# A change to a kernel

A Trainium2 kernel in raw Bass. Each change is traced through the code before it is run; then its result is given, and at the end why.

## The inputs

From the reference program:

~~~python
D_MODEL = 1024
BATCH = 1
SEQ = 1024
DEPTH = 1
DEC_BATCH = 1
DEC_SEQ = 32
PAST_LEN = 1024
CHUNK = 64
N_HEADS = 16
N_KV_HEADS = 4
HEAD_DIM = 64
GROUP = N_HEADS // N_KV_HEADS
WINDOW = 128
N_BACK_CHUNKS = WINDOW // CHUNK
D_ATTN = N_HEADS * HEAD_DIM
D_KV = N_KV_HEADS * HEAD_DIM
D_LRU = D_MODEL
N_LRU_BLOCKS = 16
LRU_BLOCK = D_LRU // N_LRU_BLOCKS
LRU_C = 8.0
LRU_CONV_W = 4
D_FF = 3 * D_MODEL
FFN_CONV_W = 3
N_BRANCH = 2
D_IN = 2 * D_LRU + D_ATTN + 2 * D_KV + N_BRANCH * D_MODEL
IN_SPLITS = [D_LRU, 2 * D_LRU, 2 * D_LRU + D_ATTN, 2 * D_LRU + D_ATTN + D_KV, 2 * D_LRU + D_ATTN + 2 * D_KV]
EPS = 1e-6
NEG = -1e30
kernel_name = "hawk_swa_sink_convffn_stream"
~~~

The reference program's inputs, by name, type and shape:

~~~text
x_prompt: float32 [1, 1024, 1024]
x_sample: float32 [1, 32, 1024]
state_lru_conv: float32 [1, 1, 3, 1024]
state_lru_h: float32 [1, 1, 1024]
cache_k: float32 [1, 1, 128, 4, 64]
cache_v: float32 [1, 1, 128, 4, 64]
state_ffn_conv: float32 [1, 1, 2, 3072]
g_mix: float32 [1, 1024]
w_in: float32 [1, 1024, 5632]
b_gate: float32 [1, 2048]
w_lru_conv: float32 [1, 4, 1024]
b_lru_conv: float32 [1, 1024]
w_lru_a: float32 [1, 16, 64, 64]
b_lru_a: float32 [1, 1024]
w_lru_i: float32 [1, 16, 64, 64]
b_lru_i: float32 [1, 1024]
lru_lambda: float32 [1, 1024]
g_q: float32 [1, 64]
g_k: float32 [1, 64]
attn_sink: float32 [1, 16]
w_br_lru: float32 [1, 1024, 1024]
w_br_attn: float32 [1, 1024, 1024]
w_out: float32 [1, 1024, 1024]
g_ffn: float32 [1, 1024]
w_up: float32 [1, 1024, 6144]
w_ffn_conv: float32 [1, 3, 3072]
b_ffn_conv: float32 [1, 3072]
w_down: float32 [1, 3072, 1024]
~~~

## The kernel

This version passes the check below. Parts that the changes do not touch are left out, as marked.

~~~python
from contextlib import ExitStack
import concourse.bass as bass
import numpy as np
from concourse import mybir
F32 = mybir.dt.float32
F32R = mybir.dt.float32r
ACT = mybir.ActivationFunctionType
ALU = mybir.AluOpType
AXX = mybir.AxisListType.X
P = 128
DM, SEQ, DSEQ, PAD = 1024, 1024, 32, 4
NKV, HD, CHUNK, WIN = 4, 64, 64, 128
DFF = 3 * DM
KT = DM // P
# ... lines 15 to 17 left out
CHUNKS = [(0, 354), (354, 354), (708, 352)]
# ... lines 19 to 28 left out
PAIR_F = PAIR_O + KT // 2
FFN_PARTS = FT // KT
PAIRS_PER_PART = KT + KT // 2
NPAIR = PAIR_F + FFN_PARTS * PAIRS_PER_PART
NSLOT = 2 * NPAIR
def out_before(p):
    return 3 * (p if p <= PAIR_V else p - 1)
# ... lines 36 to 59 left out
class Count:
    def __init__(self, sem):
        self.sem, self.n, self.turns = sem, 0, []
    def inc(self, ins):
        ins.then_inc(self.sem, 1)
# ... lines 65 to 76 left out
def build(nc, xT, W, wab, vecs, mats, kc, vc, yT, o_lconv, o_h, o_fconv, o_kp, o_ks, o_vp, o_vs):
    ctx = ExitStack()
    with ctx:
        def sem(name):
            return ctx.enter_context(nc.semaphore(name))
        base = [(nc.sbuf_base + 63) // 64 * 64]
        end = nc.sbuf_usable_end
        def place(name, shape, dt, at=None):
            size = 4 * int(np.prod(shape[1:]))
            if at is None:
                at = base[0]
# ... lines 88 to 90 left out
        def sb(name, shape, dt=F32, at=None):
            return place(name, shape, dt, at)[0]
        FULL = [P, KT, T]
        x_hi, _ = place("x_hi", FULL, F32R)
        x_lo, _ = place("x_lo", FULL, F32R)
# ... lines 96 to 98 left out
        resid = sb("resid", FULL, F32, at_c)
        sqsum = sb("sqsum", FULL, F32, at_d)
        h_hi = sb("h_hi", FULL, F32R, at_d)
        h_lo = sb("h_lo", FULL, F32R, at_e)
        act_hi, act_lo = x_hi, x_lo
# ... lines 104 to 110 left out
        pt = sb("pt", [P, 2, 4 * P], F32, at_e + 6 * T * 4)
        kout = sb("kout", [P, 2, WIN + DSEQ], F32, at_e + (5 * T * 4 + 31) // 32 * 32)
        w_raw, w_hi, w_lo = [], [], []
        for s in range(2):
            r, at = place(f"w_raw{s}", [P, DM], F32)
            w_raw.append(r)
            w_lo.append(sb(f"w_lo{s}", [P, DM], F32R, at))
            w_hi.append(sb(f"w_hi{s}", [P, DM], F32R))
        vec = sb("vec", [P, NVEC])
        mat = sb("mat", [P, 3, P])
        ident, ones, bones = mat[:, 0, :], mat[:, 1, :], mat[:, 2, :]
        halfb = sb("halfb", [P, 4 * KT])
        lamc = sb("lamc", [P, 2, KT])
        lam_t = sb("lam_t", [P, 5, KT])
        st_lconv = sb("st_lconv", [P, KT, 2, LRU_HIST])
        st_h = sb("st_h", [P, KT, 2])
        st_fconv = sb("st_fconv", [P, FT, 2, FFN_HIST])
        negsink = sb("negsink", [P, 12])
        epsc = sb("epsc", [P, 2])
        warm = sb("warm", [P, 1])
        tr = base[0]
        gates_bytes = 3 * 1440
        GG = [sb(f"GG{i}", [P, 354], F32, tr + 1440 * i) for i in range(3)]
        U = sb("U", [P, LRU_HIST + T], F32, tr)
        base[0] += gates_bytes
        FA = sb("FA", [P, T])
        FI = sb("FI", [P, T])
        FS = sb("FS", [P, T])
        XC = [sb(f"XC{i}", [P, 354]) for i in range(3)]
        wabs = sb("wabs", [P, 2, P])
        at = [tr]
        def ta(name, shape):
            size = 4 * int(np.prod(shape[1:]))
            t = sb(name, shape, F32, at[0])
            at[0] += (size + 31) // 32 * 32
            assert at[0] <= end
# ... lines 147 to 150 left out
        prS = ta("prS", [P, 2, 2 * P])
        kcs = ta("kcs", [P, 2, WIN])
        vcs = ta("vcs", [P, 2 * P])
        rq = ta("rq", [P, 2, 2, 2 * NC + 2])
        nrq = ta("nrq", [P, 2, 2, 2 * NC + 2])
        small = [ta(f"small{i}", [P, 6, 4]) for i in range(2)]
        at = [tr]
        GB = ta("GB", [P, FFN_HIST + T])
        GC = [ta(f"GC{i}", [P, 354]) for i in range(3)]
        GV = [ta(f"GV{i}", [P, 354]) for i in range(3)]
        at = [tr]
# ... lines 162 to 170 stand in the diff
        def V(name, i=0, n=1):
            a, _ = VEC[name]
            return vec[:, a + i:a + i + n]
        def VD(name, i, n=1):
            a, _ = VEC[name]
            return vec[:, bass.ds(i + a, n)]
        def row(t, k, c0, cn):
            if isinstance(k, int):
                return t[:, k, c0:c0 + cn]
            return t[:, bass.ds(k, 1), c0:c0 + cn].rearrange("p a n -> p (a n)")
# ... lines 181 to 187 stand in the diff
        s_cache = sem("cache_loaded")
        s_xres = [sem(f"residual_x_loaded{k}") for k in range(2)]
        s_wab = sem("lru_gate_weights_loaded")
        wx_loaded, wy_loaded = sem("wx_loaded"), sem("wy_loaded")
        wx_ready, wy_ready = sem("wx_ready"), sem("wy_ready")
        w_hi_done = sem("w_hi_done")
        x_done, y_done = sem("x_done"), sem("y_done")
        x_act, y_act = sem("x_freed_by_act"), sem("y_freed_by_act")
        x_dve, y_dve = sem("x_freed_by_dve"), sem("y_freed_by_dve")
        act_c, dve_c = sem("act_chain"), sem("dve_chain")
        s_eps, s_exp_lam, s_lamc = sem("eps_set"), sem("exp_lambda"), sem("lambda_ready")
        n_sq, n_acc, n_ps, n_rt, n_dg, n_bc, n_f32, n_hi, n_lo = (
            sem(f"norm_{x}") for x in ("squares", "summed", "psum", "root", "diagonals", "broadcast", "f32", "hi", "lo"))
        n_rbc = sem("norm_factor_copied")
        m2_hi, m2_lo = sem("sum_of_branches_hi"), sem("sum_of_branches_lo")
        f_act = sem("ffn_gated")
        h_ps, h_rt, h_rdy = (sem(f"heads_norm_{x}") for x in ("psum", "root", "ready"))
        a_sink = sem("att_sink_less_top")
        v_done, v_free = sem("v_done"), sem("v_freed")
        a_kc, a_qs, a_qrt, a_S, a_stat, a_exp, a_nrm, a_T, a_ev, a_O, a_hi, a_lo = (
            sem(f"att_{x}") for x in ("cached_k_scaled", "q_sums", "q_roots", "scores", "stats", "exp", "normalised", "transposed",
                                      "p_copied", "out", "hi", "lo"))
        r_fix, r_x0, r_xc, r_ps, r_tanh, r_in, r_sqa, r_om, r_root, r_h, r_z, r_hi, r_lo = (
            sem(f"lru_{x}") for x in ("history", "x0", "xc", "psum", "tanh", "inputs", "a_squared", "one_minus_a2", "root", "h",
                                      "z", "hi", "lo"))
        m_mrg, m_hi, m_lo = sem("merged"), sem("merged_hi"), sem("merged_lo")
        f_fix, f_c0, f_conv, f_gelu, f_hi, f_lo = (
            sem(f"ffn_{x}") for x in ("history", "c0", "conv", "gelu", "hi", "lo"))
        s_out = sem("outputs_stored")
        s_own = [sem(f"own_{x}") for x in ("pool", "pe", "act")]
# ... lines 218 to 242 left out
        SUMS_BANK, SUMS_COL = (6, 3), (0, 2 * P)
# ... lines 244 to 252 left out
        def fill_of(g):
            if g < Q1_BLOCKS:
                p0, first, n = PAIR_Q1, sum(Q1_STEPS[:g]), Q1_STEPS[g]
            elif g < BLOCKS - 1:
# ... lines 257 to 261 left out
            for i in range(first, first + n):
                c = chunk_of(p0, i // KT)
                if not work or work[-1][0] != c:
                    work.append((c, []))
                work[-1][1].append(i % KT)
            return work
        def filled_in(g):
            return [c for c, ks in fill_of(g) if ks[-1] == KT - 1]
        LAST_CHUNKS = [chunk_of(PAIR_G, c) for c in range(3 * G_TILES + 1, 3 * KT)]
        @block.sync
        def _(sp):
            sp.dma_start(vec[:, :], vecs).then_inc(s_vec, 16)
            sp.dma_start(w_raw[0][:, :], W[0]).then_inc(wx_loaded, 16)
            for n, (c0, cn) in enumerate(CHUNKS):
                for h in range(2):
                    kk = slice(h * KT // 2, (h + 1) * KT // 2)
                    sp.dma_start(resid[:, kk, c0:c0 + cn], xT[kk, :, c0:c0 + cn].rearrange("k p n -> p k n")).then_inc(s_x[2 * n + h], 16)
# ... lines 279 to 285 stand in the diff
            sp.wait_ge(r_lo, START + 3 * KT)
            sp.dma_start(o_lconv, st_lconv[:, :, :, :]).then_inc(s_out, 16)
            sp.dma_start(o_h, st_h[:, :, :]).then_inc(s_out, 16)
            sp.wait_ge(f_lo, 3 * FT)
            sp.dma_start(o_fconv, st_fconv[:, :, :, :]).then_inc(s_out, 16)
            for k in range(KT):
                sp.wait_ge(x_dve if k % 2 == 0 else y_dve, (X_END if k % 2 == 0 else Y_END) - 3 * (KT // 2 - 1 - k // 2))
                sp.dma_start(yT[k], resid[:, k, :]).then_inc(s_out, 16)
            sp.wait_ge(s_out, 16 * (6 + 3 + KT))
        @block.gpsimd
        def _(pool):
            def split(p, slots=(0, 1)):
                for s in slots:
                    loaded, ready = ((wx_loaded, wx_ready), (wy_loaded, wy_ready))[s]
                    pool.wait_ge(loaded, p * 16 + 16)
                    if not isinstance(p, int):
                        pool.sem_inc(s_own[0], 1)
                    nc.gpsimd.tensor_scalar(w_hi[s][:, :], w_raw[s][:, :], 1.0, 0.0, ALU.mult, ALU.add).then_inc(w_hi_done, 1)
                    pool.wait_ge(w_hi_done, p * 2 + (s + 1))
                    nc.gpsimd.tensor_tensor(w_lo[s][:, :], w_raw[s][:, :], w_hi[s][:, :].bitcast(F32), ALU.subtract).then_inc(ready, 1)
# ... lines 306 to 323 stand in the diff
            def tile(s, i, p0, hi, lo, free=None, freed=None, before=None, after=None):
                pe.wait_ge(wx_ready if s == 0 else wy_ready, i + (p0 + 1))
                for n, (c0, cn) in enumerate(CHUNKS):
                    if free is not None:
                        pe.wait_ge(free, freed + (n - 2))
                    chunk(s, n, hi, lo, None if before is None else lambda k: before(n, k))
                    if after is not None:
                        after(n)
            def loop_tiles(p0, trips, hix, lox, hiy, loy, fx, x0, fy, y0):
                with pe.Fori(0, trips) as i:
                    tile(0, i, p0, hix, lox, fx, i * 3 + x0)
                    tile(1, i, p0, hiy, loy, fy, i * 3 + y0)
            def last_row(sem_, value):
                def before(n, k):
                    if k == KT - 1:
                        pe.wait_ge(sem_, value + (n + 1))
                return before
            def norm_sums(n):
                pe.wait_ge(n_acc, START + n + 1)
                if n:
                    pe.wait_ge(n_dg, n)
                for b, (_, off) in enumerate(NORM_BLOCKS[3 * n:3 * n + 3]):
                    c0, at = CHUNKS[n][0] + off, 6 * n + 2 * b
                    last = nc.tensor.matmul(bank[6][:, at:at + 2], nacc[:, c0:c0 + P], ones[:, 0:2], start=True, stop=True)
                last.then_inc(n_ps, 1)
            def norm_spread(n):
                pe.wait_ge(n_dg, n + 1)
                if n:
                    pe.wait_ge(n_rbc, n)
                for b, (_, off) in enumerate(NORM_BLOCKS[3 * n:3 * n + 3]):
                    last = nc.tensor.matmul(bank[7][:, off:off + P], ones, dg[:, 3 * n + b, :], start=True, stop=True)
                last.then_inc(n_bc, 1)
            def unscaled(s, n, beside=None):
                def before(k):
                    if s == 0:
                        pe.wait_ge(x_rlo, KT * n + k + 1)
                    if beside is not None:
                        beside(k)
                chunk(s, n, x_hi, x_lo, before)
            pe.wait_ge(s_zero, 1)
# ... lines 364 to 372 left out
            def v_half(tt, s):
                t0 = tt * P if tt < SEQ // P else T - P
                to = bank[tt % 6]
                for k in range(4 * s, 4 * s + 4):
                    for j, (w, x) in enumerate(((w_hi, x_hi), (w_hi, x_lo), (w_lo, x_hi))):
                        last = nc.tensor.matmul(to[:, 0:2 * P], x[:, k, t0:t0 + P], w[s][:, (k % 4) * 2 * P:(k % 4 + 1) * 2 * P],
                                                start=(k == 0 and j == 0), stop=(k == KT - 1 and j == 2))
                return last
            def query_sums(a, b):
                for u in range(units_of(b)):
                    t0 = SMP if b == NC else b * CHUNK + u * DSEQ
                    sq = q_sq[a][:, t0:t0 + DSEQ, :].rearrange("p t r -> p (t r)")
                    at = SUMS_COL[a] + 2 * (2 * b + u)
                    last = nc.tensor.matmul(bank[SUMS_BANK[a]][:, at:at + 2], sq, bones[:, 0:P:HD], start=True, stop=True)
                if b == NC:
                    last.then_inc(a_qs, 1)
            def scores(g):
# ... lines 390 to 396 left out
                lo = max(0, b - 2) * CHUNK
                for u in range(units_of(b)):
                    for e in range(2):
                        rows = slice(64 * e, 64 * e + 64)
                        q = queries(q_rows[a], e, b, u)
                        if b == NC:
                            nc.tensor.matmul(bank[4 + e][:, 0:DSEQ], q, kG[a][rows, SMP:T], start=True, stop=True)
                            last = nc.tensor.matmul(bank[4 + e][:, DSEQ:DSEQ + WIN], q, kcs[rows, a, :], start=True, stop=True)
                        else:
                            n = keys_of(b)[1]
                            last = nc.tensor.matmul(bank[4 + e][:, u * 192:u * 192 + n], q, kG[a][rows, lo:lo + n], start=True, stop=True)
                last.then_inc(a_S, 1)
            def transposes(g):
# ... lines 410 to 413 left out
                for i, (c0, kn, _) in enumerate(groups_of(b)):
                    for v in range(2 * units_of(b)):
                        last = nc.tensor.transpose(bank[6 + i][0:kn, v * P:v * P + P], pr_of(b)[:, v, c0:c0 + kn], ident)
                last.then_inc(a_T, 1)
            def product(g):
# ... lines 419 to 424 left out
                for e in range(2):
                    ch = slice(a * P + 64 * e, a * P + 64 * e + 64)
                    for i, (_, kn, m) in enumerate(groups):
                        v = vcs[0:kn, ch] if m is None else vtok[0:kn, m, ch]
                        last = nc.tensor.matmul(bank[3][64 * e:64 * e + 64, 0:n], v, pt[0:kn, i, e * n:e * n + n],
                                                start=(i == 0), stop=(i == len(groups) - 1))
                last.then_inc(a_O, 1)
            def beside(s, p, n, ks):
                if ks[0] == 0:
                    if n == 0:
                        pe.wait_ge(wx_ready if s == 0 else wy_ready, p + 1)
                    if s == 1:
                        pe.wait_ge(x_act, out_before(p) + n + 1)
                    elif p == PAIR_Q1:
                        pe.wait_ge(v_free, 7 + n)
                    else:
                        pe.wait_ge(y_act, out_before(p) + n - 2)
                chunk(s, n, x_hi, x_lo, to=n, ks=ks)
            def fill(work):
                for (s, p, n), ks in work:
                    beside(s, p, n, ks)
            pe.wait_ge(wx_ready, 1)
            unscaled(0, 0)
            pe.wait_ge(wy_ready, 1)
            unscaled(1, 0)
            unscaled(0, 1)
            unscaled(0, 2)
# ... lines 452 to 463 stand in the diff
                    key_sum(0, 1)
                elif (n, k) == (1, 0):
                    key_sum(0, 2)
# ... lines 467 to 477 stand in the diff
            for tt in range(6):
                pe.wait_ge(*((x_act, out_before(2) + tt + 1) if tt < 3 else (y_act, out_before(2) + tt - 2)))
                v_half(tt, 0)
            pe.wait_ge(wy_ready, PAIR_V + 1)
            for tt in range(3):
                v_half(tt, 1).then_inc(v_done, 1)
            pe.wait_ge(h_rt, 6)
            for tt in range(6, 9):
                pe.wait_ge(v_free, tt - 5)
                v_half(tt, 0).then_inc(x_done, 1)
                if tt == 6:
# ... lines 489 to 493 left out
            v_half(6, 1).then_inc(y_done, 1)
            pe.wait_ge(v_free, 6)
            scores(0)
            for tt in range(7, 9):
                v_half(tt, 1).then_inc(y_done, 1)
            (s, p, n), ks = fill_of(0)[0]
            beside(s, p, n, ks[:6])
            scores(1)
            transposes(0)
            beside(s, p, n, ks[6:])
            fill(fill_of(0)[1:])
            for g in range(1, BLOCKS):
# ... lines 506 to 509 left out
                if g in SUMS_AT:
                    pe.wait_ge(x_act, out_before(PAIR_G))
                    pe.wait_ge(y_act, out_before(PAIR_G))
# ... lines 513 to 522 left out
            tile(0, 0, PAIR_B, c_hi, d_lo, y_act, out_before(PAIR_B))
            tile(1, 0, PAIR_B, c_hi, d_lo)
            loop_tiles(PAIR_B + 1, KT // 2 - 1, c_hi, d_lo, c_hi, d_lo, x_dve, X_DVE["B"] + 3, y_dve, Y_DVE["B"] + 3)
            def gated(p0, stage, between=None, second=None, before=None):
                xa, ya, xd = X_ACT[stage], Y_ACT[stage], X_DVE[stage]
                tile(0, 0, p0, x_hi, x_lo, x_act, xa)
                if between is not None:
                    between()
                tile(1, 0, p0, x_hi, x_lo, y_act, ya, before=second)
                pe.wait_ge(x_act, xa + 3)
                if before is not None:
                    pe.wait_ge(r_lo, START + 3 * (KT - 1))
                tile(0, 0, p0 + 1, c_hi, d_lo, before=before)
                tile(1, 0, p0 + 1, x_hi, x_lo, y_act, ya + 3)
                with pe.Fori(0, KT - 3) as i:
                    tile(0, i, p0 + 2, c_hi, d_lo, x_dve, i * 3 + (xd + 3))
                    tile(1, i, p0 + 2, x_hi, x_lo, y_act, i * 3 + (ya + 6))
                tile(0, 0, p0 + KT - 1, c_hi, d_lo, x_dve, xd + 3 * (KT - 2))
                tile(1, 0, p0 + KT - 1, c_hi, d_lo, y_act, ya + 3 * (KT - 1))
# ... lines 542 to 547 left out
            tile(0, 0, PAIR_R, x_hi, x_lo, x_dve, X_DVE["G0"])
# ... lines 549 to 565 left out
            def second_norm(n, k):
                if k == KT - 1:
                    pe.wait_ge(m2_lo, 3 * (KT - 1) + n + 1)
                if (n, k) == (0, KT - 1):
                    pe.wait_ge(n_acc, START + 3 + 3 * KT)
                    for m, (c0, _) in enumerate(CHUNKS):
                        for b, (_, off) in enumerate(NORM_BLOCKS[3 * m:3 * m + 3]):
                            at = 2 * (3 * m + b)
                            last = nc.tensor.matmul(bank[6][:, at:at + 2], nacc[:, c0 + off:c0 + off + P], ones[:, 0:2], start=True, stop=True)
                    last.then_inc(n_ps, 1)
                elif n == 2 and k in (0, KT // 2):
                    second_spread(k // (KT // 2))
            def second_spread(m):
# ... lines 579 to 581 left out
                for b, (_, off) in enumerate(NORM_BLOCKS[3 * m:3 * m + 3]):
                    last = nc.tensor.matmul(bank[7 - m % 2][:, off:off + P], ones, dg[:, 3 * m + b, :], start=True, stop=True)
                last.then_inc(n_bc, 1)
            def up(f, j, before=None, second=None):
                pair = f * PAIRS_PER_PART + j
                tile(0, pair, PAIR_F, h_hi, h_lo, x_dve, f * (UP + DOWN) + j * 3 + X_DVE["F"], before=before)
                tile(1, pair, PAIR_F, h_hi, h_lo, y_dve, f * (UP + DOWN) + j * 3 + Y_DVE["F"], before=second)
            def down(f):
                pe.wait_ge(f_lo, f * (3 * KT) + 3 * (KT - 1))
                pe.sem_inc(s_own[1], 1)
                with pe.Fori(0, KT // 2) as j:
                    pair = f * PAIRS_PER_PART + j
                    tile(0, pair, PAIR_F + KT, act_hi, act_lo, x_dve, f * (UP + DOWN) + j * 3 + (X_DVE["F"] + UP),
                         before=last_row(f_lo, f * (3 * KT) + 3 * (KT - 1)))
# ... lines 596 to 598 left out
            with pe.Fori(0, KT - 1) as j:
                up(0, j + 1)
            down(0)
            with pe.Fori(0, FFN_PARTS - 1) as i:
                f = i + 1
                with pe.Fori(0, KT) as j:
# ... lines 605 to 607 left out
        def _(act):
            A = nc.scalar.activation
            def wait(sem_, value):
                act.wait_ge(sem_, value)
                act.sem_inc(s_own[2], 1)
            def norm_root(n):
                act.wait_ge(n_ps, n + 1)
                A(nst[:, 0, 6 * n:6 * n + 6], bank[6][:, 6 * n:6 * n + 6], ACT.Sqrt, bias=epsc[:, 0:1], scale=1.0 / DM).then_inc(n_rt, 1)
            def norm_copy(n):
                c0, cn = CHUNKS[n]
                act.wait_ge(n_bc, n + 1)
                A(rbc[:, c0:c0 + cn], bank[7][:, 0:cn], ACT.Copy).then_inc(n_rbc, 1)
            def unscaled_hi(n, h):
                c0, cn = CHUNKS[n]
                act.wait_ge(s_x[2 * n + h], 16)
                for k in range(4 * h, 4 * h + 4):
                    A(x_hi[:, k, c0:c0 + cn], resid[:, k, c0:c0 + cn], ACT.Copy, scale=V("g_mix", k)).then_inc(x_rhi, 1)
            def scaled_hi(n):
                c0, cn = CHUNKS[n]
                act.wait_ge(y_done, 3 + n + 1)
                for k in range(KT):
                    act.wait_ge(n_f32, KT * n + k + 1)
                    A(x_hi[:, k, c0:c0 + cn], resid[:, k, c0:c0 + cn], ACT.Copy).then_inc(n_hi, 1)
# ... lines 631 to 635 left out
            act.sem_inc(r_tanh, START)
            act.wait_ge(s_eps, 1)
            A(warm[:, :], epsc[:, 0:1], ACT.Sqrt)
            act.wait_ge(wx_loaded, 16)
            A(w_hi[0][:, :], w_raw[0][:, :], ACT.Copy).then_inc(s_w0, 1)
# ... lines 641 to 644 left out
            def head_copy(s, p, n):
                c0, cn = CHUNKS[n]
                act.wait_ge(x_done if s == 0 else y_done, 3 * p + n + 1)
                A((kG[s] if p == 0 else q_rows[0][:, :, s])[:, c0:c0 + cn], bank[3 * s + n][:, 0:cn], ACT.Copy).then_inc(x_act if s == 0 else y_act, 1)
            for n in (1, 2):
                for h in range(2):
                    unscaled_hi(n, h)
            head_copy(0, 0, 0)
            head_copy(1, 0, 0)
            squares(1)
            head_copy(0, 0, 1)
            norm_root(0)
            squares(2)
# ... lines 658 to 678 stand in the diff
                c0, cn = CHUNKS[n]
                act.wait_ge(x_done if s == 0 else y_done, 3 * p + n + 1)
                A(to[:, c0:c0 + cn], bank[b][:, 0:cn], ACT.Copy)
                A(square[:, c0:c0 + cn], bank[b][:, 0:cn], ACT.Square).then_inc(x_act if s == 0 else y_act, 1)
            def key_root(a, c):
                c0, cn = CHUNKS[c]
                m = 3 * a + c
                act.wait_ge(h_ps, m + 1)
                if m > 2:
                    act.wait_ge(h_rdy, m - 2)
                A(irms[:, c0:c0 + cn], bank[6 + m % 2][:, 0:cn], ACT.Sqrt, bias=epsc[:, 0:1], scale=1.0 / HD).then_inc(h_rt, 1)
            def v_out(tt):
                act.wait_ge(*((v_done, tt + 1) if tt < 6 else (y_done, 3 * PAIR_V + tt - 5)))
                A(vtok[:, tt, :], bank[tt % 6][:, 0:2 * P], ACT.Copy).then_inc(v_free, 1)
# ... lines 693 to 696 left out
            def exps(g):
                a, b = block_of(g)
                act.wait_ge(a_stat, g + 1)
                sm, (at, keys), nu = small[g % 2], keys_of(b), 2 * units_of(b)
                for v in range(nu):
                    e, u = (v // 2, v % 2) if nu == 4 else (v, 0)
                    A(pr_of(b)[:, v, at:at + keys], bank[4 + e][:, u * 192:u * 192 + keys], ACT.Exp,
# ... lines 704 to 706 left out
            def att_hi(g):
# ... lines 708 to 710 left out
                A(c_hi[:, 4 * a:4 * a + 4, columns(b)], bank[3][:, 0:4 * cn].rearrange("p (t r) -> p r t", r=4),
                  ACT.Copy).then_inc(a_hi, 1)
            def gate_out(s, p, n):
                c0, cn = CHUNKS[n]
                j = GATES[2 * (p - PAIR_G) + s]
                act.wait_ge(x_done if s == 0 else y_done, 3 * p + n + 1)
                A(merged[:, j, c0:c0 + cn], bank[n][:, 0:cn], ACT.Tanh, bias=halfb[:, KT + j:KT + j + 1],
                  scale=0.5).then_inc(x_act if s == 0 else y_act, 1)
            def head_squares(p, s_):
                for n, (c0, cn) in enumerate(CHUNKS):
                    to, square = (kG[s_], k_sq[s_]) if p == 0 else (q_rows[0][:, :, s_], q_sq[0][:, :, s_])
                    act.wait_ge(h_scl, 6 * p + 3 * s_ + n + 1)
                    A(square[:, c0:c0 + cn], to[:, c0:c0 + cn], ACT.Square).then_inc(h_sqd, 1)
            def last_queries(s_):
                for n in range(3):
                    head_out(s_, 2, n, q_rows[0][:, :, 2 + s_], q_sq[0][:, :, 2 + s_], 3 * s_ + n)
# ... lines 727 to 780 left out
            def first_gate(p0, half0):
                for n, (c0, cn) in enumerate(CHUNKS):
                    act.wait_ge(x_done, 3 * p0 + n + 1)
                    A(GG[n][:, 0:cn], bank[n][:, 0:cn], ACT.Tanh, bias=halfb[:, half0:half0 + 1], scale=0.5).then_inc(x_act, 1)
            def gates(p0, half0, stage):
                def gate(i, n):
                    cn = CHUNKS[n][1]
                    wait(y_done, i * 3 + (3 * p0 + n + 1))
                    wait(x_dve, i * 3 + (X_DVE[stage] + n + 1))
                    A(GG[n][:, 0:cn], bank[3 + n][:, 0:cn], ACT.Tanh, bias=halfb[:, cols(i + (half0 + 1), 1)],
                      scale=0.5).then_inc(y_act, 1)
                def merged_hi(k):
                    act.wait_ge(m_mrg, 3 * k + 3)
                    A(row(x_hi, k, 0, T), row(merged, k, 0, T), ACT.Copy, scale=0.5).then_inc(m_hi, 1)
# ... lines 795 to 797 left out
                act.wait_ge(y_done, 3 * (p0 + KT - 1))
# ... lines 799 to 806 left out
            def lru_u(j, n):
                c0, cn = CHUNKS[n]
                wait(x_done, j * 3 + (3 * PAIR_R + n + 1))
                A(U[:, LRU_HIST + c0:LRU_HIST + c0 + cn], bank[n][:, 0:cn], ACT.Copy).then_inc(x_act, 1)
# ... lines 811 to 828 left out
            def lru_gelu(j):
                for n, (c0, cn) in enumerate(CHUNKS):
                    wait(y_done, j * 3 + (3 * PAIR_R + n + 1))
                    A(row(sqsum, j, c0, cn), bank[3 + n][:, 0:cn], ACT.Gelu_apprx_tanh).then_inc(y_act, 1)
            def lru_hi(j):
                for n, (c0, cn) in enumerate(CHUNKS):
                    wait(r_z, j * 3 + (n + 1))
                    A(row(c_hi, j, c0, cn), FA[:, c0:c0 + cn], ACT.Copy).then_inc(r_hi, 1)
# ... lines 837 to 872 left out
            for n, (c0, cn) in enumerate(CHUNKS):
                act.wait_ge(m_mrg, 3 * (KT - 1) + n + 1)
                A(row(x_hi, KT - 1, c0, cn), row(merged, KT - 1, c0, cn), ACT.Copy, scale=0.5).then_inc(m_hi, 1)
            act.wait_ge(y_done, 3 * PAIR_O)
# ... lines 877 to 880 left out
            def h_parts(i, s, n):
                (c0, cn), free, freed = CHUNKS[n], (x_dve, y_dve)[s], (X_DVE, Y_DVE)[s]["O"]
                wait(free, i * 3 + (freed + n + 1))
                A(row(h_hi, i * 2 + s, c0, cn), row(resid, i * 2 + s, c0, cn), ACT.Copy, scale=VD("g_ffn", i * 2 + s)).then_inc(m2_hi, 1)
                wait(n_acc, i * 6 + (START + 3 + 3 * s + n - 5))
                A(ntmp[3 * s + n][:, 0:cn], row(resid, i * 2 + s, c0, cn), ACT.Square).then_inc(n_sq, 1)
            with act.Fori(0, KT // 2) as i:
# ... lines 888 to 891 left out
            A(nst[:, 0, :], bank[6][:, 0:2 * len(NORM_BLOCKS)], ACT.Sqrt, bias=epsc[:, 0:1], scale=1.0 / DM).then_inc(n_rt, 1)
            for n, (c0, cn) in enumerate(CHUNKS):
                act.wait_ge(n_bc, 3 + n + 1)
                A(rbc[:, c0:c0 + cn], bank[7 - n % 2][:, 0:cn], ACT.Copy).then_inc(n_rbc, 1)
            with act.Fori(0, FFN_PARTS) as f:
                with act.Fori(0, KT) as j:
# ... lines 898 to 906 left out
                    for n, (c0, cn) in enumerate(CHUNKS):
                        wait(f_act, ft * 3 + (3 + n + 1))
                        A(row(act_hi, j, c0, cn), GV[n][:, 0:cn], ACT.Copy).then_inc(f_hi, 1)
        @block.vector
        def _(dve):
# ... lines 912 to 916 left out
            def norm_scale(n):
# ... lines 918 to 920 left out
                D.tensor_scalar(m, bank[6][:, 6 * n:6 * n + 6], -0.5 / DM, -0.5 * EPS, ALU.mult, ALU.add)
                link(D.tensor_tensor(t, y, y, ALU.mult))
                link(D.tensor_tensor(t, t, m, ALU.mult))
                link(D.scalar_tensor_tensor(y, t, 1.5, y, ALU.add, ALU.mult))
                for b in range(3):
                    last = D.tensor_scalar(dg[:, 3 * n + b, :], ident, y[:, 2 * b:2 * b + 1], None, ALU.mult)
                last.then_inc(n_dg, 1)
            def unscaled_lo(n, ks=range(KT)):
                c0, cn = CHUNKS[n]
                for k in ks:
                    dve.wait_ge(x_rhi, KT * n + k + 1)
                    D.scalar_tensor_tensor(x_lo[:, k, c0:c0 + cn], resid[:, k, c0:c0 + cn], V("g_mix", k),
                                           x_hi[:, k, c0:c0 + cn].bitcast(F32), ALU.mult, ALU.subtract).then_inc(x_rlo, 1)
            def norm_rows(n):
                c0, cn = CHUNKS[n]
                dve.wait_ge(n_rbc, n + 1)
                for k in range(KT):
                    D.scalar_tensor_tensor(resid[:, k, c0:c0 + cn], resid[:, k, c0:c0 + cn], V("g_mix", k),
                                           rbc[:, c0:c0 + cn], ALU.mult, ALU.mult).then_inc(n_f32, 1)
            def scaled_lo(n):
                c0, cn = CHUNKS[n]
                for k in range(KT):
                    dve.wait_ge(n_hi, KT * n + k + 1)
                    D.tensor_tensor(x_lo[:, k, c0:c0 + cn], resid[:, k, c0:c0 + cn],
                                    x_hi[:, k, c0:c0 + cn].bitcast(F32), ALU.subtract).then_inc(n_lo, 1)
            def head_scale(p, s_):
                for n, (c0, cn) in enumerate(CHUNKS):
# ... lines 948 to 953 stand in the diff
            dve.sem_inc(f_act, 3)
            dve.sem_inc(r_lo, START)
            D.memset(epsc[:, 0:1], EPS)
            D.memset(epsc[:, 1:2], HD * EPS).then_inc(s_eps, 1)
            dve.wait_ge(s_w0, 1)
            D.tensor_tensor(w_lo[0][:, :], w_raw[0][:, :], w_hi[0][:, :].bitcast(F32), ALU.subtract).then_inc(wx_ready, 1)
            def x_sums(n, h):
                c0, cn = CHUNKS[n]
                ck, r = slice(c0, c0 + cn), h * KT // 2
                dve.wait_ge(n_sq, 2 * n + h + 1)
                link(D.tensor_tensor(sqsum[:, r:r + 2, ck], sqsum[:, r:r + 2, ck], sqsum[:, r + 2:r + 4, ck], ALU.add))
                link(D.tensor_tensor(sqsum[:, r, ck], sqsum[:, r, ck], sqsum[:, r + 1, ck], ALU.add))
                if h:
                    D.tensor_tensor(nacc[:, ck], sqsum[:, 0, ck], sqsum[:, KT // 2, ck], ALU.add).then_inc(n_acc, 1)
# ... lines 968 to 970 left out
            unscaled_lo(1)
            x_sums(0, 1)
            unscaled_lo(2)
            dve.wait_ge(s_mat, 16)
            norm_scale(0)
            x_sums(1, 0)
            x_sums(1, 1)
            norm_rows(0)
            norm_scale(1)
            x_sums(2, 0)
# ... lines 981 to 990 stand in the diff
            link(D.tensor_scalar(negsink[:, :], V("sink_p", 0, 12), -1.0, None, ALU.mult))
            def key_norm(a, c):
                c0, cn = CHUNKS[c]
                ck = slice(c0, c0 + cn)
                dve.wait_ge(h_rt, 3 * a + c + 1)
                link(D.reciprocal(irms[:, ck], irms[:, ck]))
                link(D.scalar_tensor_tensor(kG[a][:, ck], kG[a][:, ck], V("g_k"), irms[:, ck], ALU.mult, ALU.mult))
                if c == 2:
                    D.tensor_copy(kout[:, a, 0:WIN], kG[a][:, SEQ - WIN:SEQ])
                    link(D.tensor_copy(kout[:, a, WIN:WIN + DSEQ], kG[a][:, SMP:T]))
# ... lines 1001 to 1007 left out
            def stats(g):
# ... lines 1009 to 1022 left out
                D.tensor_tensor(sm[:, 2, 0:nu], sm[:, 1, 0:nu], negsink[:, sink0:sink0 + nu], ALU.subtract).then_inc(a_sink, 1)
            def normalise(g):
                b = block_of(g)[1]
                sm, (at, keys), nu = small[g % 2], keys_of(b), 2 * units_of(b)
                dve.wait_ge(a_exp, g + 1)
                link(D.tensor_tensor(sm[:, 5, 0:nu], sm[:, 4, 0:nu], sm[:, 3, 0:nu], ALU.add))
                link(D.reciprocal(sm[:, 5, 0:nu], sm[:, 5, 0:nu]))
                for v in range(nu):
                    last = D.tensor_scalar(pr_of(b)[:, v, at:at + keys], pr_of(b)[:, v, at:at + keys], sm[:, 5, v:v + 1], None, ALU.mult)
                last.then_inc(a_nrm, 1)
            def p_out(g):
# ... lines 1034 to 1038 left out
                else:
                    for i, (_, kn, _) in enumerate(groups):
                        last = D.tensor_copy(pt[0:kn, i, 0:n], bank[6 + i][0:kn, 0:n])
                    last.then_inc(a_ev, 1)
            def att_lo(g):
# ... lines 1044 to 1047 left out
                D.tensor_tensor(d_lo[here], bank[3][:, 0:4 * cn].rearrange("p (t r) -> p r t", r=4), c_hi[here].bitcast(F32),
                                ALU.subtract).then_inc(a_lo, 1)
# ... lines 1050 to 1072 left out
            e, s_, s2, ac = (lam_t[:, i, :] for i in (1, 2, 3, 4))
# ... lines 1074 to 1086 left out
            dve.wait_ge(x_act, out_before(PAIR_B))
            dve.wait_ge(y_act, out_before(PAIR_B))
            with dve.Fori(0, KT // 2) as i:
                for s, (done, free) in enumerate(((x_done, x_dve), (y_done, y_dve))):
                    for n, (c0, cn) in enumerate(CHUNKS):
                        dve.wait_ge(done, i * 3 + (3 * PAIR_B + n + 1))
                        D.scalar_tensor_tensor(row(merged, i * 2 + s, c0, cn), row(merged, i * 2 + s, c0, cn), 1.0,
                                               bank[3 * s + n][:, 0:cn], ALU.add, ALU.mult).then_inc(free, 1)
            dve.wait_ge(s_out, 16 * 6)
            def joins(p0, stage, join, then):
                ya = Y_ACT[stage]
                def one(j, n):
                    dve.wait_ge(y_act, j * 3 + (ya + n - 2))
                    dve.wait_ge(x_done, j * 3 + (3 * p0 + 3 + n + 1))
                    join(j, n, XB, x_dve)
                dve.wait_ge(x_act, X_ACT[stage] + 3)
# ... lines 1103 to 1110 left out
            def last_join(p0, stage, join, then):
                for n in range(3):
                    dve.wait_ge(y_act, Y_ACT[stage] + 3 * (KT - 2) + n + 1)
                    dve.wait_ge(y_done, 3 * (p0 + KT - 1) + n + 1)
# ... lines 1115 to 1118 left out
            def lru_history(j):
                dve.wait_ge(x_act, j * 3 + (X_ACT["R"] + 3))
# ... lines 1121 to 1132 left out
            def lru_inputs(j, n):
# ... lines 1134 to 1136 left out
                D.scalar_tensor_tensor(FI[:, ck], FI[:, ck], 1.0, XC[n][:, 0:cn], ALU.add, ALU.mult).then_inc(r_in, 1)
                dve.wait_ge(r_sqa, j * 3 + (n + 1))
                D.scalar_tensor_tensor(FS[:, ck], FS[:, ck], 1.0, row(resid, j, c0, cn), ALU.add, ALU.mult).then_inc(r_om, 1)
            def lru_scan(j):
# ... lines 1141 to 1144 left out
                D.tensor_tensor_scan(FI[:, SMP:T], FA[:, SMP:T], FI[:, SMP:T], VD("h0", j), ALU.mult, ALU.add).then_inc(r_h, 1)
# ... lines 1146 to 1148 left out
                for n, (c0, cn) in enumerate(CHUNKS):
                    dve.wait_ge(y_act, j * 3 + (Y_ACT["R"] + n + 1))
                    D.tensor_tensor(FA[:, c0:c0 + cn], FI[:, c0:c0 + cn], row(sqsum, j, c0, cn), ALU.mult).then_inc(r_z, 1)
            def lru_lo(j):
                for n, (c0, cn) in enumerate(CHUNKS):
                    dve.wait_ge(r_hi, j * 3 + (n + 1))
                    D.tensor_tensor(row(d_lo, j, c0, cn), FA[:, c0:c0 + cn], row(c_hi, j, c0, cn).bitcast(F32),
                                    ALU.subtract).then_inc(r_lo, 1)
# ... lines 1157 to 1174 left out
            def join_lru(j, n, banks, freed):
                c0, cn = CHUNKS[n]
                D.scalar_tensor_tensor(GV[n][:, 0:cn], GG[n][:, 0:cn], 1.0, banks[n][:, 0:cn], ALU.add, ALU.mult).then_inc(freed, 1)
                dve.wait_ge(freed, Y_DVE["G0"] + n + 1 if freed is y_dve else j * 3 + (X_DVE["G0"] + n + 1))
                D.tensor_tensor(row(merged, j, c0, cn), row(merged, j, c0, cn), GV[n][:, 0:cn], ALU.add).then_inc(m_mrg, 1)
            def merged_lo(k):
                dve.wait_ge(m_hi, k + 1)
                D.scalar_tensor_tensor(row(x_lo, k, 0, T), row(merged, k, 0, T), 0.5, row(x_hi, k, 0, T).bitcast(F32),
                                       ALU.mult, ALU.subtract).then_inc(m_lo, 1)
            def last_merged_lo(n):
                c0, cn = CHUNKS[n]
                dve.wait_ge(m_hi, KT + n)
                D.scalar_tensor_tensor(row(x_lo, KT - 1, c0, cn), row(merged, KT - 1, c0, cn), 0.5,
                                       row(x_hi, KT - 1, c0, cn).bitcast(F32), ALU.mult, ALU.subtract).then_inc(m_lo, 1)
# ... lines 1189 to 1193 left out
            def h_out(i, s, n):
                (c0, cn), done, free = CHUNKS[n], (x_done, y_done)[s], (x_dve, y_dve)[s]
                dve.wait_ge(done, i * 3 + (3 * PAIR_O + n + 1))
                D.tensor_tensor(row(resid, i * 2 + s, c0, cn), bank[3 * s + n][:, 0:cn], row(sqsum, i * 2 + s, c0, cn),
                                ALU.add).then_inc(free, 1)
                dve.wait_ge(m2_hi, i * 6 + (3 * s + n + 1))
                D.scalar_tensor_tensor(row(h_lo, i * 2 + s, c0, cn), row(resid, i * 2 + s, c0, cn), VD("g_ffn", i * 2 + s),
                                       row(h_hi, i * 2 + s, c0, cn).bitcast(F32), ALU.mult, ALU.subtract).then_inc(m2_lo, 1)
                dve.wait_ge(n_sq, i * 6 + (6 + 3 * s + n + 1))
                dve.wait_ge(n_acc, i * 6 + (START + 3 + 3 * s + n - 2))
                D.tensor_tensor(nacc[:, c0:c0 + cn], nacc[:, c0:c0 + cn], ntmp[3 * s + n][:, 0:cn], ALU.add).then_inc(n_acc, 1)
# ... lines 1205 to 1215 left out
            for b in range(len(NORM_BLOCKS)):
                last = D.tensor_scalar(dg[:, b, :], ident, y[:, 2 * b:2 * b + 1], None, ALU.mult)
                if b % 3 == 2:
                    last.then_inc(n_dg, 1)
            dve.wait_ge(n_rbc, 3 + 3)
            link(D.memset(GB[:, 0:FFN_HIST], 0.0))
            with dve.Fori(0, FFN_PARTS) as f:
                ch.enter(f, 4 * KT)
                with dve.Fori(0, KT) as j:
# ... lines 1225 to 1227 left out
                    for n, (c0, cn) in enumerate(CHUNKS):
                        dve.wait_ge(x_done, p3 + (3 * PAIR_F + n + 1))
# ... lines 1230 to 1267 left out
def kernel(**inputs):
# ... lines 1269 to 1284 left out
    slots = []
# ... lines 1286 to 1297 left out
    W = np.stack(slots)
# ... lines 1299 to 1326 left out
    for name, a in (("xT", xT.reshape(KT, P, T)), ("W", W), ("wab", wab), ("vecs", vecs), ("mats", mats), ("kc", kc), ("vc", vc)):
        arrays[name] = ct(a)
        args.append(nc.dram_tensor(name, list(a.shape), F32, kind="ExternalInput").ap())
    outs = dict(yT=[KT, P, T], lconv=[P, KT, 2, LRU_HIST], h=[P, KT, 2], fconv=[P, FT, 2, FFN_HIST],
                kp=[2, P, WIN], ks=[2, P, DSEQ], vp=[WIN, 2 * P], vs=[DSEQ, 2 * P])
    for name, shape in outs.items():
        args.append(nc.dram_tensor("o_" + name, shape, F32, kind="ExternalOutput").ap())
# ... lines 1334 to 1341 left out
    def last(r_):
# ... lines 1343 to 1346 left out
~~~

## The check

Each version is built for the chip and then run in the instruction-level simulator with its race detector on. The run must end, and the outputs must be finite and agree with the reference within bounds. A version can fail by a data race, a semaphore race, a deadlock, NaN or inf, wrong values, a read of memory that it has not written, or a refusal by the build. The simulator fills memory that was never written with NaN and refuses most reads of bytes that still belong to an earlier tile.

## Change 1, to the kernel above

~~~diff
--- before.py
+++ after.py
@@ -162,9 +162,13 @@
         nacc = ta("nacc", [P, T])
         nst = ta("nst", [P, 4, 2 * len(NORM_BLOCKS)])
         dg = ta("dg", [P, len(NORM_BLOCKS), P])
+        at_n = at[0]
         ntmp = [ta(f"ntmp{i}", [P, 354]) for i in range(6)]
         rbc = ta("rbc", [P, T])
         zeros = ntmp[0]
+        early = sb("w_early", [P, DM], F32, at_n)
+        w_lo.append(sb("w_early_lo", [P, DM], F32R, at_n))
+        w_hi.append(sb("w_early_hi", [P, DM], F32R, at_n + 4 * DM))
         bankpair = [ctx.enter_context(nc.psum_tensor(f"banks{b}", [P, 2, 512], F32)) for b in range(4)]
         bank = [bankpair[b // 2][:, b % 2, :] for b in range(8)]
         XB, YB = bank[0:3], bank[3:6]
@@ -181,7 +185,8 @@
         def cols(c0, n):
             return slice(c0, c0 + n) if isinstance(c0, int) else bass.ds(c0, n)
         s_vec, s_mat = sem("tables_loaded"), sem("matrices_loaded")
-        s_zero, s_w0 = sem("zeros_set"), sem("first_weights_hi")
+        s_zero, s_w0, s_w5 = sem("zeros_set"), sem("first_weights_hi"), sem("sixth_weights_hi")
+        s_early, s_ehi, e_ready = sem("early_weights_loaded"), sem("early_weights_hi"), sem("early_weights_ready")
         x_rhi, x_rlo = sem("x_hi_unscaled"), sem("x_lo_unscaled")
         h_scl, h_sqd = sem("heads_scaled"), sem("heads_squared")
         s_x = [sem(f"x_loaded{i}") for i in range(2 * len(CHUNKS))]
@@ -279,7 +284,16 @@
                     if (n, h) == (0, 0):
                         sp.dma_start(w_raw[1][:, :], W[1]).then_inc(wy_loaded, 16)
             sp.dma_start(mat[:, :, :], mats).then_inc(s_mat, 16)
-            with sp.Fori(0, NPAIR - 1) as i:
+            sp.wait_ge(x_done, 1)
+            sp.dma_start(early[:, :], W[4]).then_inc(s_early, 16)
+            sp.wait_ge(x_done, 3)
+            sp.dma_start(w_raw[0][:, :], W[2]).then_inc(wx_loaded, 16)
+            sp.wait_ge(y_done, 3)
+            sp.dma_start(w_raw[1][:, :], W[3]).then_inc(wy_loaded, 16)
+            sp.sem_inc(wx_loaded, 16)
+            sp.wait_ge(y_done, 6)
+            sp.dma_start(w_raw[1][:, :], W[5]).then_inc(wy_loaded, 16)
+            with sp.Fori(2, NPAIR - 1) as i:
                 for s, (done, loaded) in enumerate(((x_done, wx_loaded), (y_done, wy_loaded))):
                     sp.wait_ge(done, i * 3 + 3)
                     sp.dma_start(w_raw[s][:, :], W[bass.ds(i * 2 + (2 + s), 1)].rearrange("a p n -> (a p) n")).then_inc(loaded, 16)
@@ -306,18 +320,28 @@
             nc.gpsimd.memset(zeros[:, :], 0.0).then_inc(s_zero, 1)
             pool.sem_inc(w_hi_done, 1)
             split(0, (1,))
-            with pool.Fori(0, NPAIR - 1) as i:
+            pool.wait_ge(s_early, 16)
+            pool.wait_ge(x_rlo, 3 * KT)
+            nc.gpsimd.tensor_scalar(w_hi[2][:, :], early[:, :], 1.0, 0.0, ALU.mult, ALU.add).then_inc(s_ehi, 1)
+            pool.wait_ge(s_ehi, 1)
+            nc.gpsimd.tensor_tensor(w_lo[2][:, :], early[:, :], w_hi[2][:, :].bitcast(F32), ALU.subtract).then_inc(e_ready, 1)
+            split(1)
+            pool.sem_inc(wx_ready, 1)
+            pool.sem_inc(w_hi_done, 2)
+            pool.wait_ge(s_w5, 1)
+            nc.gpsimd.tensor_tensor(w_lo[1][:, :], w_raw[1][:, :], w_hi[1][:, :].bitcast(F32), ALU.subtract).then_inc(wy_ready, 1)
+            with pool.Fori(2, NPAIR - 1) as i:
                 split(i + 1)
         @block.tensor
         def _(pe):
-            def chunk(s, n, hi, lo, before=None, to=None, ks=range(KT)):
+            def chunk(s, n, hi, lo, before=None, to=None, ks=range(KT), wt=None):
                 cc, cn = CHUNKS[n]
                 out = bank[3 * s + n if to is None else to]
                 for k in ks:
                     if before is not None:
                         before(k)
                     for j, (w, x) in enumerate(((w_hi, hi), (w_hi, lo), (w_lo, hi))):
-                        last = nc.tensor.matmul(out[:, 0:cn], w[s][:, k * P:(k + 1) * P], x[:, k, cc:cc + cn],
+                        last = nc.tensor.matmul(out[:, 0:cn], w[s if wt is None else wt][:, k * P:(k + 1) * P], x[:, k, cc:cc + cn],
                                                 start=(k == 0 and j == 0), stop=(k == KT - 1 and j == 2))
                 if ks[-1] == KT - 1:
                     last.then_inc(x_done if s == 0 else y_done, 1)
@@ -452,12 +476,18 @@
             pe.wait_ge(s_mat, 16)
             norm_sums(0)
             unscaled(1, 1, lambda k: k == 6 and norm_spread(0))
-            unscaled(1, 2, lambda k: k == 6 and norm_sums(1))
-            def scales_between(n, k):
-                if (n, k) == (1, 4):
-                    norm_spread(1)
-                elif (n, k) == (2, 4):
-                    norm_sums(2)
+            unscaled(1, 2)
+            def scales_between(t):
+                def before(n, k):
+                    if (t, n, k) == (0, 0, 4):
+                        norm_sums(1)
+                    elif (t, n, k) == (0, 2, 0):
+                        norm_spread(1)
+                    elif (t, n, k) == (1, 0, 2):
+                        norm_sums(2)
+                    elif (t, n, k) == (1, 1, 2):
+                        norm_spread(2)
+                return before
             def keys_between(n, k):
                 if (n, k) == (0, 4):
                     key_sum(0, 0)
@@ -467,11 +497,12 @@
                     key_sum(1, 0)
                 elif (n, k) == (2, 0):
                     key_sum(1, 1)
-            def scaled(n, k):
-                pe.wait_ge(n_lo, KT * n + k + 1)
-            tile(0, 0, 1, x_hi, x_lo, x_act, out_before(1), before=scales_between)
-            tile(1, 0, 1, x_hi, x_lo, y_act, out_before(1), before=lambda n, k: (n, k) == (1, 4) and norm_spread(2))
-            tile(0, 0, 2, x_hi, x_lo, x_act, out_before(2), before=scaled)
+            tile(0, 0, 1, x_hi, x_lo, x_act, out_before(1), before=scales_between(0))
+            tile(1, 0, 1, x_hi, x_lo, y_act, out_before(1), before=scales_between(1))
+            pe.wait_ge(e_ready, 1)
+            for n in range(3):
+                pe.wait_ge(x_act, out_before(2) + n - 2)
+                chunk(0, n, x_hi, x_lo, lambda k: pe.wait_ge(n_lo, KT * n + k + 1), wt=2)
             tile(1, 0, 2, x_hi, x_lo, y_act, out_before(2), before=keys_between)
             key_sum(1, 2)
             pe.wait_ge(wx_ready, PAIR_V + 1)
@@ -658,21 +689,23 @@
             head_copy(0, 0, 2)
             norm_copy(0)
             head_copy(1, 0, 1)
+            head_copy(1, 0, 2)
             norm_root(1)
-            head_copy(1, 0, 2)
             norm_copy(1)
             act.wait_ge(n_acc, START + 3)
             head_copy(0, 1, 0)
             head_copy(0, 1, 1)
             norm_root(2)
             head_copy(0, 1, 2)
+            norm_copy(2)
             scaled_hi(0)
             head_copy(1, 1, 0)
-            norm_copy(2)
             scaled_hi(1)
             head_copy(1, 1, 1)
             scaled_hi(2)
             head_copy(1, 1, 2)
+            act.wait_ge(wy_loaded, 3 * 16)
+            A(w_hi[1][:, :], w_raw[1][:, :], ACT.Copy).then_inc(s_w5, 1)
             A(halfb[:, 0:2 * KT], V("bg_lru", 0, 2 * KT), ACT.Copy, scale=0.5)
             A(halfb[:, 2 * KT:4 * KT], V("b_a", 0, 2 * KT), ACT.Copy, scale=0.5)
             def head_out(s, p, n, to, square, b):
@@ -948,6 +981,7 @@
                     to = kG[s_] if p == 0 else q_rows[0][:, :, s_]
                     dve.wait_ge(x_act if s_ == 0 else y_act, 3 * p + n + 1)
                     D.tensor_tensor(to[:, c0:c0 + cn], to[:, c0:c0 + cn], rbc[:, c0:c0 + cn], ALU.mult).then_inc(h_scl, 1)
+                    dve.wait_ge(h_scl, 6 * p + 3 * s_ + n + 1)
             dve.sem_inc(x_dve, 3)
             dve.sem_inc(y_dve, 3)
             dve.sem_inc(n_acc, START)
@@ -981,10 +1015,11 @@
             x_sums(2, 1)
             norm_rows(1)
             norm_scale(2)
+            norm_rows(2)
             scaled_lo(0)
-            norm_rows(2)
             scaled_lo(1)
             scaled_lo(2)
+            dve.wait_ge(n_lo, 3 * KT)
             for p in range(2):
                 for s_ in range(2):
                     head_scale(p, s_)
~~~

### Trace

1. Hunks in order.
   - Placement: `early` and `w_lo[2]` at `at_n`, `w_hi[2]` at `at_n + 4*DM`, over `ntmp`.
   - New semaphores `s_w5`, `s_early`, `s_ehi`, `e_ready`.
   - SP: pairs 1 and 2 are loaded by hand (W[4] into `early`, W[2], W[3], W[5]), with a bare `sp.sem_inc(wx_loaded, 16)`; the loop starts at 2.
   - Pool: early split, `split(1)`, bare increments of `wx_ready` and `w_hi_done`, low half of W[5]; the loop starts at 2.
   - PE: `chunk` gains `wt`; norm sums and spreads move into pair 1; pair 2 slot 0 uses weights 2.
   - ACT: `norm_copy(2)` and `head_copy(1, 0, 2)` move; it makes `w_hi[1]` for W[5].
   - DVE: a wait after each `head_scale`; `norm_rows(2)` moves up; a wait on `n_lo`.

2. Space of the overlay. T = 354+354+352 = 1060. Each `ntmp` is 1416 bytes padded to 1440, so six take 8640. `early` covers offsets 0 to 4096 and `w_hi[2]` 4096 to 8192. That stays below `rbc` at 8640, so the live `rbc` is untouched. Sharing `early` with `w_lo[2]` follows the raw/low pattern of `w_raw0`. No new space is claimed past the old end of this group.

3. Does W[4] overwrite `zeros` (`ntmp[0]`) while PE still reads it? PE waits `s_zero` before its warm-up, whose lines are left out. The DMA waits `x_done >= 1`, raised by the last matmul of `unscaled(0, 0)`, later in PE order. The Trainium skill says matmuls start and complete in program order, so this holds for matmuls issued before that point. Other users of those bytes (attention tiles based at the same `tr`) have partly omitted placements; the printed `ntmp` writes come in `h_parts`, much later.

4. Early weights: `s_early >= 16` gates Pool's high part, `s_ehi >= 1` the low part, and `e_ready` gates PE. `s_early` has one DMA and no other increment. `w_hi[2]` and `w_lo[2]` are therefore written before `chunk(..., wt=2)` reads them. The chunk lambda uses `n` at once, so n_lo is 1..8, 9..16, 17..24 as before.

5. SP counts. `wx_loaded` is 16 after W[0]. `sp.wait_ge(x_done, 3)` precedes W[2], adding 16 when it lands. Then come `sp.wait_ge(y_done, 3)`, W[3], and `sp.sem_inc(wx_loaded, 16)`. The total is 48 and loop trip i=2 adds W[6] for 64. Pool's `split(3)` waits 3*16+16 = 64, which matches; trip i=2 waits `x_done >= 9`, given by pair 2. The last trip, i = NPAIR-2, loads pair NPAIR-1, unchanged. Totals agree.

6. Question: can an intermediate wait be met by the wrong increment? `split(1)` executes `pool.wait_ge(loaded, p * 16 + 16)` with p=1, slot 0: `wx_loaded >= 32`. From 16, either W[2]'s DMA (+16) or SP's bare `sem_inc` (+16) reaches 32. Does anything make SP wait for W[2] before the bare increment? The only wait between is `y_done >= 3`. That is reached by `unscaled(1, 0)`, `unscaled(1, 1)` and `unscaled(1, 2)`, which use W[1] in slot 1. None needs W[2]; PE first waits `wx_ready >= 2` in `tile(0, 0, 1)`, after them. So the chain from W[2]'s issue to the bare increment contains no completion of W[2].

7. Consequence: 16 + SP's 16 = 32 can release Pool with W[2] still in flight, and `nc.gpsimd.tensor_scalar(w_hi[0][:, :], w_raw[0][:, :], ...)` would read a half-loaded buffer. A mixed count is possible too: the skill's DMA page says an HWDGE semaphore climbs engine by engine and that only the full increment shows the data landed. Usually two chunks of matmuls give W[2] time to land, so values may well be right, but time is not an order. The two increments and the wait at 32 remain unordered.

8. The other bare increments. `pool.sem_inc(wx_ready, 1)` follows slot 1's wait on `w_hi_done >= 4`; PE's wait for 2 is aimed at slot 0's low write. That write precedes slot 1's `tensor_scalar` on the same engine, though the skill warns that Pool's cores are not in step from one instruction to the next; each core still finishes its own share in order, and the instruction completes over all cores. This is milder. `w_hi_done`: 1, 2, 3, 4, then +2 = 6, then `split(3)` waits 7 and 8. Its increment follows the wait for 4, so it is ordered.

9. W[5]: `y_done >= 6` gates its DMA, so PE is done with W[3]'s halves. ACT waits `wy_loaded >= 48`; W[3]'s 32 was consumed by Pool before PE could reach `y_done` 6, so 48 means W[5] landed. `s_w5` then gates Pool's low half, giving `wy_ready` 3 for pair 2. This closes.

10. Does the norm reordering hang? `norm_sums(1)` at (0,0,4) raises n_ps to 2, and ACT's `norm_root(1)` follows head copies whose banks are done. DVE `norm_scale(1)` raises n_dg to 2 after `norm_rows(0)` (n_rbc 1), and PE's `norm_spread(1)` needs exactly those. ACT's `norm_copy(2)` needs n_bc 3 from pair 1 slot 1 chunk 1, whose waits on `y_act` are met by the three `head_copy(1, 0, n)` already past. `scaled_hi(0)` waits `y_done >= 4` and n_f32; DVE issues `norm_rows(2)` before `scaled_lo(0)`, needing n_rbc 3, which ACT raises before `scaled_hi(0)`. No cycle is found.

11. `head_scale` adds waits 6p+3s+n+1: 1 to 12 in order, each on its own increment. These cannot hang. `n_lo >= 24` is met by `scaled_lo(2)`.

12. Weighing: step 6 is structural and holds on every schedule, since a wait at 32 can be met by two unordered increments of one semaphore. The half-loaded read of step 7 depends on timing and would come behind it. Everything else closes on printed lines. The forecast is a semaphore race on `wx_loaded`.

Verdict before the run: it fails with a semaphore race (chance of passing: 17 in 100).

### Result

The version failed with a semaphore race.

~~~text
SemaphoreRace: SP (I-137) increments semaphore 122:wx_loaded from 32 to 48 and is not ordered after Pool (I-205)'s wait for it >= 32, which can be met by SP (I-134) (incremented it to 32) and also by this update: on hardware the wait may pass after either.
~~~

## Trying a fix

Step 6 found it: I-137 is the bare `sp.sem_inc(wx_loaded, 16)`, I-134 W[2]'s load, I-205 slot 0's wait in `split(1)`. The increment must follow `sp.wait_ge(y_done, 6)`, which PE reaches only past that Pool wait. Step 8's bare `wx_ready` increment gets likewise a place behind `s_w5`.

~~~diff
--- before.py
+++ after.py
@@ -291,6 +291,6 @@
             sp.wait_ge(y_done, 3)
             sp.dma_start(w_raw[1][:, :], W[3]).then_inc(wy_loaded, 16)
+            sp.wait_ge(y_done, 6)
             sp.sem_inc(wx_loaded, 16)
-            sp.wait_ge(y_done, 6)
             sp.dma_start(w_raw[1][:, :], W[5]).then_inc(wy_loaded, 16)
             with sp.Fori(2, NPAIR - 1) as i:
@@ -327,7 +327,7 @@
             nc.gpsimd.tensor_tensor(w_lo[2][:, :], early[:, :], w_hi[2][:, :].bitcast(F32), ALU.subtract).then_inc(e_ready, 1)
             split(1)
-            pool.sem_inc(wx_ready, 1)
             pool.sem_inc(w_hi_done, 2)
             pool.wait_ge(s_w5, 1)
+            pool.sem_inc(wx_ready, 1)
             nc.gpsimd.tensor_tensor(w_lo[1][:, :], w_raw[1][:, :], w_hi[1][:, :].bitcast(F32), ALU.subtract).then_inc(wy_ready, 1)
             with pool.Fori(2, NPAIR - 1) as i:
~~~

`y_done` 6 needs `wy_ready` 2, which Pool raises after its wait for 32, so the bare increment follows that wait. `s_w5` follows W[5], issued after `y_done` 6, so PE's wait for `wx_ready` 2 has passed. Totals stay 48 before W[6] and 3 before pair 3, and no earlier wait needs the moved increments, so no deadlock appears. The remaining risk is a hidden race over the `ntmp` bytes, whose other users are partly left out. Chance of passing: 84 in 100.

The patched version passed the check.

The run confirms that with both increments moved the version passes the check; it was not run on a chip. It cures the fault: only W[2]'s load can now make the 32. The `wx_ready` move may add more order than needed. The early load, the overlay and the hand-loaded pairs all stay. The try's "must follow `sp.wait_ge(y_done, 6)`" is too strict: an SP wait for `x_done` 4, which PE also reaches only past Pool's wait for 32, or for `wx_loaded` 32 just before the bare increment would order it too (neither was run).

## Why change 1 failed

The message names the missing order after the wait. The whole rule is that an increment that could also meet a wait must be ordered after that wait, or after the increments that the wait counted. The bare one was ordered after neither. A chip could be harmed too, by Pool released onto a half-written `w_raw[0]` (not run). Before the change only loads raised `wx_loaded`, and W[4]'s load waited for `x_done` 6, which PE could reach only after Pool's wait for 32.

The trace in hindsight. Step 6 decided it, and step 7 drew the consequence. Step 5's totals recount correctly (48, then 64), and right totals did not hide the race.

Step 1 says "a wait after each `head_scale`"; the wait stands inside the chunk loop, three per call, which fits the 12 of step 11. Step 1 also says that norm sums and spreads "move into pair 1"; only `norm_sums(1)` enters it from pair 0, while `norm_spread(1)`, `norm_sums(2)` and `norm_spread(2)` were already in pair 1 and shift within it. Step 12 says "Everything else closes on printed lines"; step 3 leaned on the left-out warm-up and partly omitted placements, and step 8 ended only at "milder".

Step 8's bare `w_hi_done` increment stands as it was in the patched version, while the `wx_ready` one comes later there. The pass also settles, for the check, the overlay and the norm order.

To carry over. Where a bare `sem_inc` makes up for a skipped load on a DMA's semaphore, check each earlier wait on that semaphore: if the increment is ordered neither after that wait nor after the increments that the wait counts, it can stand in for the data.
